# A change to a kernel

A Trainium2 kernel in raw Bass. Each change is traced through the code before it is run; then its result is given, and at the end why.

## The inputs

From the reference program:

~~~python
D_MODEL = 1024
BATCH = 1
SEQ = 512
DEPTH = 1
RET_HEADS = 4
RET_DK = 128
RET_DV = 256
RET_CHUNK = 128
ROPE_BASE = 10000.0
ATT_PATTERNS = ((128, 1), (512, 4), (2048, 16))
ATT_GROUPS = 3
ATT_HEADS_PER_GROUP = 4
ATT_HEADS = ATT_GROUPS * ATT_HEADS_PER_GROUP
ATT_DH = 128
ATT_QBLOCK = 128
REL_BUCKETS = 32
REL_MAX_EXACT = REL_BUCKETS // 2
REL_MAX_DIST = 2048
N_EXPERTS = 32
TOP_K = 4
D_EXPERT = D_MODEL
SWIGLU_LIMIT = 7.0
SWIGLU_ALPHA = 1.702
MOE_BLOCK = 128
EPS = 1e-6
GN_EPS = 1e-5
RET_QK_W = RET_HEADS * RET_DK
RET_V_W = RET_HEADS * RET_DV
ATT_W = ATT_HEADS * ATT_DH
ATT_OUT_W = ATT_HEADS_PER_GROUP * ATT_DH
IN_SPLITS = (RET_QK_W, RET_QK_W, RET_V_W, RET_V_W, ATT_W, ATT_W, ATT_W, D_MODEL, D_MODEL)
IN_W = 9728
MIX_WIDTH = D_MODEL
DA_HEADS = 4
DA_QK_DIM = 64
DA_V_DIM = 2 * DA_QK_DIM
DA_WIDTH = DA_HEADS * DA_V_DIM
GLA_HEADS = 4
GLA_V_DIM = 64
GLA_K_DIM = GLA_V_DIM // 2
GLA_WIDTH = GLA_HEADS * GLA_V_DIM
GLA_GATE_RANK = 16
GLA_GATE_NORM = 16.0
def setup_inputs(seed=0):
    out = dict(first_inputs(seed))
    for name, value in second_inputs(seed + 1).items():
        if name != "x":
            out[name + "_2"] = value
    for name, value in third_inputs(seed + 2).items():
        if name != "x":
            out[name + "_3"] = value
    return out
def setup_inputs(seed=0):
    import zlib
    import numpy as np
    out = dict(_drawn_inputs(seed))
    spreads = {}
    factors = {'b_mlp1': 5.074,
     'b_mlp2': 5.02,
     'rwkv_k_k_3': 6.966,
     'rwkv_ln_w_3': 8.0,
     'rwkv_ln_b_3': 8.0,
     'norm_final_3': 2.692}
    for name, (base, spread) in spreads.items():
        noise = np.random.default_rng([zlib.crc32(name.encode()), seed]).standard_normal(out[name].shape)
        drawn = base * np.exp(spread * noise) if base else spread * noise
        out[name] = jnp.asarray(drawn.astype(out[name].dtype))
    for name, factor in factors.items():
        out[name] = (out[name] * factor).astype(out[name].dtype)
    return out
~~~

## The kernel

This version passes the check below. Parts that the changes do not touch are left out, as marked.

~~~python
import math
from contextlib import ExitStack
from dataclasses import dataclass
from typing import Callable
import numpy as np
import concourse.bass as bass
from concourse import mybir
F32 = mybir.dt.float32
F32R = mybir.dt.float32r
I32 = mybir.dt.int32
ALU = mybir.AluOpType
ACT = mybir.ActivationFunctionType
AX = mybir.AxisListType.X
P = 128
D = 1024
S = 512
NT = S // P
# ... lines 18 to 23 left out
EXPERTS = 32
# ... lines 25 to 54 left out
class Kit:
# ... lines 56 to 60 left out
        self.ident = self.sb(ctx, "identity", [P, P])
        self.ones = self.sb(ctx, "ones", [P, P])
        self.ps = ctx.enter_context(nc.psum_tensor("psum", [P, 8, 512], F32))
# ... lines 64 to 75 left out
        self.loads, self.loads_n = self.sem("loads"), 0
# ... lines 77 to 81 left out
    def sb(self, ctx, name, shape, dt=F32):
        return ctx.enter_context(self.nc.sbuf_tensor(name, shape, dt))
    def gap(self, ctx, name, nbytes, side="left"):
        ctx.enter_context(self.nc.sbuf_tensor(f"{name}_gap", [P, nbytes // 4], F32, side=side))
# ... lines 86 to 146 left out
def linear(K, stage, kind, src, per_unit, act=None, dve=None, act_runs_ahead=2):
# ... lines 148 to 212 left out
class SplitAhead:
    def __init__(self, K, n):
        self.K, self.nc = K, K.nc
# ... lines 216 to 238 left out
    def make_low(self, po, n, place):
        raw, high, low = self.views(n, place)
        po.wait_ge(self.K.rounded, self.number(n, place))
        self.nc.gpsimd.tensor_tensor(low, raw, high.bitcast(F32), ALU.subtract).then_inc(self.K.split, 1)
# ... lines 243 to 261 left out
        K, nc = self.K, self.nc
# ... lines 263 to 281 left out
class SourceAhead(SplitAhead):
# ... lines 283 to 297 left out
    def low(self, ve, i):
        ve.wait_ge(self.a_high, i + 1)
        part = self.part_of(i)
        self.nc.vector.tensor_tensor(part[:, 1, :, :], self.src[:, 2 * i:2 * i + 2, :], part[:, 0, :, :].bitcast(F32),
                                     ALU.subtract).then_inc(self.a_split, 1)
    def products(self, pe):
        K, n, x = self.K, self.first, self.part_of(0)
# ... lines 305 to 313 left out
class SplitWeights(SplitAhead):
    def __init__(self, K, stage, last=None):
# ... lines 316 to 340 left out
    def used(self, ins, place):
# ... lines 342 to 386 left out
def linear_split(K, stage, kind, src, per_unit, act=None, dve=None, act_runs_ahead=2, paired=True, tiles=None,
                 after=None, guests=(), lead=None, parts=None, hold=False, loads=None, onward=None,
                 source=None):
# ... lines 390 to 548 left out
        def scalar(sc, follow=None):
# ... lines 550 to 561 left out
        def vector(ve, follow=None):
# ... lines 563 to 602 left out
class Columns:
    def __init__(self, K, name, vectors, ctx, cols=None):
        self.K, self.vectors, self.at, r = K, vectors, {}, 0
# ... lines 606 to 617 left out
    def pe(self, pe, bank):
        K, r = self.K, self.n
        pe.wait_ge(self.loaded, 16 * len(self.vectors))
        K.nc.tensor.transpose(K.ps[:, bank, 0:r], self.raw[0:r, :], K.ident[0:r, 0:r]).then_inc(self.turned, 1)
# ... lines 622 to 624 left out
class Norm:
    def __init__(self, K, name, ctx, scale, shift, dst=None, pair=None, xn=None, junk=None):
        self.K, self.nc, self.scale, self.shift, self.dst, self.pair = K, K.nc, scale, shift, dst, pair
        self.name, n_ = name, lambda s: K.sem(f"{name}_{s}")
# ... lines 629 to 648 left out
    def act_tiles(self, sc):
# ... lines 650 to 655 left out
        def root(t):
            sc.wait_ge(self.var, t + 1)
            nc.scalar.activation(self.sd[:, t:t + 1], ss[:, 0, t:t + 1], ACT.Sqrt, scale=1.0 / D).then_inc(self.root, 1)
        def scale(t):
# ... lines 660 to 777 left out
class Modulation:
    def __init__(self, K, stage, ctx, c_cols, bias_cols, bias, gates, mods, gains, vector, sections, chunk, part_banks,
                 total_banks):
        self.K, self.nc, self.c, self.bias_cols, self.bias = K, K.nc, c_cols, bias_cols, bias
        self.gates, self.mods, self.gains, self.sections, self.chunk = gates, mods, gains, sections, chunk
        self.part_banks, self.total_banks = part_banks, total_banks
        n_ = lambda s: K.sem(f"{stage}_{s}")
# ... lines 785 to 802 left out
    def act_begin(self, sc):
        self.nc.scalar.activation(self.cv, self.c, ACT.Sigmoid).then_inc(self.sig_done, 1)
    def dve_constants(self, ve):
        K, nc = self.K, self.nc
# ... lines 807 to 819 left out
        K, ahead = self.K, len(self.part_banks)
# ... lines 821 to 842 left out
    def dve_section(self, ve, i):
        K, nc, out, s = self.K, self.nc, self.total(i), self.sections[i]
        sec, half = s // 2, s % 2
        ve.wait_ge(self.summed, i + 1)
        if sec in (2, 5):
            ve.wait_ge(self.loaded, 16 * self.gate_loads)
            gate = self.gates[:, sec // 3, half * 512:(half + 1) * 512]
            nc.vector.tensor_tensor(gate, gate, out, ALU.add).then_inc(self.evac, 1)
            return
        nc.vector.tensor_tensor(self.diag[:, :, :], out.rearrange("p (k q) -> p k q", q=P),
                                K.ident[:, :].unsqueeze(1).to_broadcast([P, 4, P]), ALU.mult).then_inc(self.evac, 1)
# ... lines 854 to 927 left out
        self.K, self.nc, self.gain = K, K.nc, gain
        n_ = lambda s: K.sem(f"{name}_{s}")
# ... lines 930 to 972 left out
def leave_and_enter(K, C, key, C3, dst, pair, xg, tile, bias, lam, M):
    nc = K.nc
    n_ = lambda s: K.sem(f"turnover_{s}")
    first, scaled, second, summed, root, inverted = (
        n_(s) for s in ("first", "scaled", "second", "summed", "root", "inverted"))
    with ExitStack() as ctx:
# ... lines 979 to 983 left out
        with nc.Block() as block:
# ... lines 985 to 995 left out
            def _(sc):
# ... lines 997 to 1010 left out
                nc.scalar.activation(sd[:, :, :], sums[:, :, :], ACT.Sqrt, scale=1.0 / D).then_inc(root, 1)
# ... lines 1012 to 1058 left out
def add_residual(K, stage, src, per_unit, gate=None, norm=None, final=None, guests=(), lead=None, parts=None, loads=None,
                 onward=None, source=None):
    nc = K.nc
    tiles, after = K.sem(f"{stage}_tiles"), norm or final
# ... lines 1063 to 1118 left out
def retention(K, pair, retpair, spare, name, rel, hot, jobs):
# ... lines 1120 to 1126 left out
    with ExitStack() as ctx:
# ... lines 1128 to 1142 left out
        ps = K.ps
        with nc.Block() as block:
# ... lines 1145 to 1205 left out
            def _(sc):
# ... lines 1207 to 1211 left out
                for h in range(RH):
# ... lines 1213 to 1232 left out
                    nc.scalar.activation(sg[:, :, :].rearrange("p t n -> p (t n)"),
                                         ps[:, 6:8, :].rearrange("p t n -> p (t n)"), ACT.Sigmoid).then_inc(g_done, 1)
# ... lines 1235 to 1242 left out
            def _(ve):
                def low_output(h):
                    ve.wait_ge(out_done, h + 1)
                    nc.vector.tensor_tensor(retpair[:, 1, 2 * h:2 * h + 2, :], ps[:, 2:4, :],
                                            retpair[:, 0, 2 * h:2 * h + 2, :].bitcast(F32), ALU.subtract).then_inc(low_done, 1)
# ... lines 1248 to 1294 left out
class BiasTables:
    def __init__(self, K, name, ctx, rel, hot_dram, jobs, heads, bank, room):
        self.K, self.nc, self.rel, self.hot_dram, self.jobs, self.heads = K, K.nc, rel, hot_dram, jobs, heads
        n_ = lambda s: K.sem(f"{name}_{s}")
# ... lines 1299 to 1301 left out
        self.rows = K.nc.dram_tensor(f"{name}_rows", (heads, self.width), F32, kind="Internal").ap()
# ... lines 1303 to 1338 left out
        self.K, self.nc, n_ = K, K.nc, lambda s: K.sem(f"b2_lam_{s}")
# ... lines 1340 to 1354 left out
        K, nc, gq, lv = self.K, self.nc, self.gq, self.lv
# ... lines 1356 to 1364 left out
        K, nc = self.K, self.nc
# ... lines 1366 to 1368 left out
def dilated(K, pair, attT, T0, T12, M):
# ... lines 1370 to 1375 left out
    scale = float(P) ** -0.5
    ps = K.ps
    with ExitStack() as ctx:
# ... lines 1379 to 1388 left out
        with nc.Block() as block:
# ... lines 1390 to 1394 left out
            def _(pe):
# ... lines 1396 to 1404 left out
                def turn_output(u):
# ... lines 1406 to 1408 left out
                    nc.tensor.transpose(ps[:, 7, 0:P], o[:, :], K.ident[:, :]).then_inc(o_turned, 1)
# ... lines 1410 to 1467 left out
            def _(sc):
# ... lines 1469 to 1475 left out
                for h in range(AH):
# ... lines 1477 to 1497 left out
                    for c in range(4):
                        u = 4 * h + c
                        sc.wait_ge(maxed, u + 1)
                        nc.scalar.activation(s[:, u % 2, :], s[:, u % 2, :], ACT.Exp, bias=nm[:, u % 2:u % 2 + 1],
                                             scale=1.0, accum_out=l[:, u % 2:u % 2 + 1]).then_inc(softmax, 1)
# ... lines 1503 to 1518 left out
            def _(ve):
                def soften(u):
# ... lines 1521 to 1524 left out
                    nc.vector.scalar_tensor_tensor(s[:, u % 2, 0:S], ps[:, b, :], scale, T0[:, h, 3 - c:3 - c + S],
                                                   ALU.mult, ALU.add).then_inc(biased, 1)
                    nc.vector.scalar_tensor_tensor(s[:, u % 2, S:], ps[:, b + 1, 0:2 * P], scale, T12[:, h, :],
# ... lines 1528 to 1554 left out
class RouteTables:
    def __init__(self, K, ctx, leave, A, gates):
        right = lambda name, shape, dt=F32: ctx.enter_context(K.nc.sbuf_tensor(f"rt_{name}", shape, dt, side="right"))
        self.K, self.A, self.gates = K, A, gates
# ... lines 1559 to 1565 stand in the diff
        self.b1_high, self.b2_gated, self.b2_high = (K.sem(f"rt_{s}") for s in ("b1_high", "b2_gated", "b2_high"))
    def sp(self, sp):
        K, A = self.K, self.A
        K.load(sp, self.w[:, :, :], A["w_router"][0].rearrange("(k p) e -> p k e", p=P))
# ... lines 1570 to 1575 left out
        K.load(sp, self.slots[:, :], A["k_slots"])
# ... lines 1577 to 1580 left out
    def b1_part(self, i):
        return self.b1[:, :].rearrange("p (a n) -> p a n", n=512)[:, :, 256 * i:256 * i + 256]
    def act_step(self, sc, j, i):
        nc, raw = self.K.nc, self.b1_raw
        if (j, i) == (1, 2):
            sc.wait_ge(self.K.loads, self.K.loads_n)
            nc.scalar.activation(self.b1_part(0), raw[:, :, 0:256], ACT.Copy).then_inc(self.b1_high, 1)
            nc.scalar.activation(self.b1_part(1), raw[:, :, 256:512], ACT.Identity, scale=1.0,
                                 bias=self.K.ones[:, 0:1]).then_inc(self.b1_high, 1)
# ... lines 1590 to 1592 left out
    def dve_step(self, ve, j, i):
        K, nc, raw, slots = self.K, self.K.nc, self.b1_raw, self.slots
        if (j, i) == (1, 2):
            ve.wait_ge(K.loads, K.loads_n)
# ... lines 1597 to 1604 stand in the diff
                                    ALU.subtract)
# ... lines 1606 to 1611 stand in the diff
def route(K, R, mix):
    nc = K.nc
    A = K.A
    logit_done, masked, placed = K.sem("rt_logits"), K.sem("rt_masked"), K.sem("rt_placed")
# ... lines 1616 to 1620 left out
    posm, gate, gsplit, h_rows = mix.posm, mix.gate, mix.gsplit, mix.rows[0]
    X, B, gT, listing = mix.X, mix.B, mix.gT, mix.listing
# ... lines 1623 to 1625 left out
    with ExitStack() as ctx:
# ... lines 1627 to 1631 left out
        mask, before = K.sb(ctx, "rt_mask", [P, NT + 2, E]), K.sb(ctx, "rt_before", [P, NT + 1, E])
# ... lines 1633 to 1644 left out
        with nc.Block() as block:
# ... lines 1646 to 1653 left out
            def _(pe):
# ... lines 1655 to 1675 left out
                nc.tensor.matmul(counts, K.ones[:, :], before[:, :, :], start=False, stop=True).then_inc(placed, 1)
# ... lines 1677 to 1689 left out
                nc.tensor.matmul(listing, K.ones[:, :], spread[:, :, :], start=True, stop=True).then_inc(listed, 1)
# ... lines 1691 to 1697 left out
            def _(sc):
# ... lines 1699 to 1703 left out
                for t in range(NT):
                    if t == 2:
                        X.act_first_high(sc, 3)
                        sc.wait_ge(masked, 1)
                        nc.scalar.activation(gate[:, :, :], lg[:, :, :], ACT.Exp).then_inc(exp_out, 1)
# ... lines 1709 to 1716 left out
            def _(ve):
# ... lines 1718 to 1730 left out
                nc.vector.tensor_copy(B["ps_row"], R.slots[:, 5:6]).then_inc(X.esel, 1)
# ... lines 1732 to 1750 left out
                nc.vector.tensor_tensor(lg[:, :, :], lg[:, :, :], m8[:, :, 0:1].to_broadcast([P, NT, E]),
                                        ALU.subtract).then_inc(masked, 1)
# ... lines 1753 to 1760 left out
                K.dve_link(nc.vector.tensor_tensor(gsplit[:, :, 1, :], g, gsplit[:, :, 0, :].bitcast(F32), ALU.subtract))
                nc.vector.tensor_copy(B["gcol"][:, :, 2:4], gsplit[:, :, 0:2, 0:1].rearrange("p t s a -> p t (s a)").bitcast(F32))\
# ... lines 1763 to 1768 left out
                K.dve_link(nc.vector.tensor_scalar(posm[:, :, :], posm[:, :, :], 1.0, None, ALU.subtract))
                nc.vector.tensor_tensor(B["gcol"][:, :, 0:1], posm[:, :, 0:1], R.from_end[:, :].unsqueeze(2), ALU.subtract)
                nc.vector.tensor_tensor(B["pick"][:, :, :], posm[:, :, 0:1].to_broadcast([P, NT, CAP]),
# ... lines 1772 to 1776 left out
                nc.vector.tensor_tensor_scan(rank[:, :], K.ones[:, 0:E * spans], held[:, :], -1.0, ALU.mult, ALU.add)\
# ... lines 1778 to 1786 left out
                nc.vector.tensor_tensor(spread[:, :, :], K.ident[:, 0:SPILLS].unsqueeze(1).to_broadcast([P, 2, SPILLS]),
# ... lines 1788 to 1794 left out
                K.dve_link(nc.vector.tensor_copy(unit_e[:, :], unit_f[:, :]))
                K.dve_link(nc.vector.tensor_scalar(unit_last[:, :], rank[:, E * spans - 1:], float(EXPERTS), None,
                                                   ALU.add))
HALVES = 6
# ... lines 1799 to 1805 stand in the diff
        n_ = lambda s: K.sem(f"moe_{s}")
        self.used, self.high, self.low = n_("used"), n_("high"), n_("low")
        self.picked, self.placed, self.read, self.staged = n_("picked"), n_("placed"), n_("read"), n_("staged")
# ... lines 1809 to 1815 stand in the diff
        self.landed = [n_(f"landed{i}") for i in range(RING)]
        self.y_stored, self.gathering, self.scattering = n_("y_stored"), n_("gathering"), n_("scattering")
        self.first = K.stream.span["moe"][0]
    def ring_slot(self, chunk):
# ... lines 1820 to 1825 left out
    def act_high(self, sc, u, j):
        chunk = j // 2
        sc.wait_ge(self.landed[self.ring_slot(chunk)], u * 32 + 16 * (chunk // RING + 1))
        sc.wait_ge(self.used, u * PER + (j - HALVES + 1))
# ... lines 1830 to 1833 left out
    def dve_low(self, ve, u, j):
        ve.wait_ge(self.high, u * PER + (j + 2))
        flat = lambda a: a.rearrange("p a n -> p (a n)")
        high = flat(self.B["high"][:, j % HALVES:j % HALVES + 2, :]).bitcast(F32)
        self.nc.vector.tensor_tensor(flat(self.low_of(j, 2)), self.K.ring[:, self.ring_slot(j // 2), :], high,
                                     ALU.subtract).then_inc(self.low, 2)
    def wait_low(self, eng, u, j):
        eng.wait_ge(self.low, u * PER + (j + 1))
    def split(self, part, eng, u, js, ahead):
        for j in js:
            if j < PER:
                part(eng, u, j)
            elif ahead:
                part(eng, u + 1, j - PER)
    def dve_pick(self, ve, v, first=False):
        nc, B = self.nc, self.B
# ... lines 1850 to 1853 left out
        nc.vector.tensor_copy(B["gcol"][:, :, 2:4], B["ps_gate"][:, :, :, bass.ds(e, 1)].rearrange("p t s a -> p t (s a)"))
        nc.vector.scalar_tensor_tensor(B["gcol"][:, :, 0:1], pos, at, B["from_end"].unsqueeze(2), ALU.subtract, ALU.subtract)
        nc.vector.scalar_tensor_tensor(B["pick"][:, :, :], pos.to_broadcast([P, NT, CAP]), at,
                                       B["iota"].unsqueeze(1).to_broadcast([P, NT, CAP]), ALU.subtract, ALU.is_equal)\
            .then_inc(self.picked, 1)
    def dve_stage(self, ve, v, first=False):
        nc, B = self.nc, self.B
# ... lines 1861 to 1867 stand in the diff
        B = self.B
        self.nc.vector.tensor_scalar(B["esel"][:, :], B["ps_row"].to_broadcast([P, CAP]),
                                     B["unit_f"][:, bass.ds(v, 1)], None, ALU.is_equal).then_inc(self.esel, 1)
    def dve_xe_low(self, ve, v):
        B = self.B
        ve.wait_ge(self.xe_high, v + 1)
        flat = lambda part: B["xe"][:, part, :, :].rearrange("p k n -> p (k n)")
        self.nc.vector.tensor_tensor(flat(1), self.K.ps[:, 4:6, :].rearrange("p a n -> p (a n)"),
                                     flat(0).bitcast(F32), ALU.subtract).then_inc(self.xe, 1)
    def dve_y(self, ve, u, m):
        B = self.B
        if m == 0:
            ve.wait_ge(self.scattered, u * 16 + 16)
        ve.wait_ge(self.used, u * PER + (PER - 1 + m))
# ... lines 1882 to 1884 left out
    def dve_unit(self, ve, u, ahead=True):
        nc, B = self.nc, self.B
        def low(*js):
            self.split(self.dve_low, ve, u, js, ahead)
        def low_of_turned(c):
            ve.wait_ge(self.aT_high, u * 4 + (c + 1))
            out = B["aT"][:, :, 2 * c:2 * c + 2, :]
            nc.vector.tensor_tensor(out[:, 1, :, :].rearrange("p a b -> p (a b)"), self.K.ps[:, 3, 0:256],
                                    out[:, 0, :, :].rearrange("p a b -> p (a b)").bitcast(F32), ALU.subtract)\
                .then_inc(self.aT, 1)
        def clamp(c):
            ve.wait_ge(self.used, u * PER + (4 * c + 4))
# ... lines 1897 to 1908 stand in the diff
        low(8)
        multiply(0)
        if ahead:
# ... lines 1912 to 1940 left out
    def pool_gather(self, po, v, first=False):
# ... lines 1942 to 1945 left out
        self.nc.gpsimd.indirect_dma_start(self.B["xg"][:, :], None, self.B["h_rows"],
                                          bass.IndirectOffsetOnAxis(ap=self.B["source"][:, 0:1], axis=0))\
            .then_inc(self.gathered, 16)
    def pool_keep(self, po, u):
# ... lines 1950 to 1952 left out
        self.nc.gpsimd.tensor_copy(self.B["rows"][:, :], self.B["source"][:, :]).then_inc(self.kept, 1)
# ... lines 1954 to 1973 left out
        self.nc.scalar.activation(self.B["xe"][:, 0, :, :].rearrange("p k n -> p (k n)"),
                                  self.K.ps[:, 4:6, :].rearrange("p a n -> p (a n)"), ACT.Copy).then_inc(self.xe_high, 1)
    def act_unit(self, sc, u, ahead=True):
# ... lines 1977 to 2002 stand in the diff
        if ahead:
            self.act_xe(sc, u + 1)
        high(25, 26, 27, 28, 29)
    def pe_place(self, pe, v, first=False):
        nc, B = self.nc, self.B
        out = B["ps_place"]
# ... lines 2009 to 2017 stand in the diff
        for k in range(KD):
            ins = self.nc.tensor.transpose(self.K.ps[:, 4 + k // 4, (k % 4) * P:(k % 4 + 1) * P],
                                           self.B["xg"][:, k * P:(k + 1) * P], self.K.ident[:, :])
        ins.then_inc(self.x_turned, 1)
    def pe_unit(self, pe, u, ahead=True):
        nc, ps, B = self.nc, self.K.ps, self.B
        def turn(c):
            pe.wait_ge(self.act_done, u * 4 + (c + 5))
            pe.wait_ge(self.aT, u * 4 + (c + 4))
            for i in range(2):
                ins = nc.tensor.transpose(ps[:, 3, i * P:(i + 1) * P], B["a"][:, c % 2, i * P:(i + 1) * P],
                                          self.K.ident[:, :])
            ins.then_inc(self.a_turned, 1)
        def product(out, lhs, j, k0, started):
            pe.wait_ge(self.high, u * PER + (j + 1))
# ... lines 2033 to 2041 left out
            ins.then_inc(self.used, 1)
        pe.wait_ge(self.xe, u + 1)
        pe.wait_ge(self.esel, u + 1)
        for c in range(4):
            pe.wait_ge(self.act_done, u * 4 + (c + 3))
            nc.tensor.matmul(ps[:, c % 2, :], B["esel"][:, :], B["b1"][:, c * 512:(c + 1) * 512], start=True, stop=False)
# ... lines 2048 to 2066 left out
class Mixture:
    def __init__(self, K, ctx, R, units, rows, gates_f):
        sb = lambda name, shape, dt=F32: K.sb(ctx, f"moe_{name}", shape, dt)
        lane = lambda i: K.hT[:, i, :].rearrange("p (b n) -> p b n", b=2)
        self.units, self.rows = units, rows
        self.posm, self.gate = sb("posm", [P, NT, EXPERTS]), sb("gate", [P, NT, EXPERTS])
# ... lines 2073 to 2075 left out
        self.listing = table[:, 400:400 + 2 * SPILLS].rearrange("p (i s) -> p i s", i=2)
        B = {"ps_posm": table[:, 0:NT * EXPERTS].rearrange("p (t e) -> p t e", e=EXPERTS),
             "ps_gate": table[:, 128:384].rearrange("p (t s e) -> p t s e", s=2, e=EXPERTS),
# ... lines 2079 to 2086 stand in the diff
             "xe": sb("xe", [P, 2, KD, CAP], F32R),
             "aT": sb("aT", [P, 2, KD, CAP], F32R), "ye": sb("ye", [P, D]),
             "high": sb("high", [P, HALVES, HALF], F32R), "low0": sb("low0", [P, 2, HALF], F32R)}
        self.B, self.X = B, Experts(K, B)
# ... lines 2091 to 2102 left out
def mixture(K, mix):
# ... lines 2104 to 2107 left out
    assert last - first == RING and 12 % RING == 0 and PER % HALVES == 0 and PER % 6 == 0
    after, B, X, y_started, y_complete = SplitAhead(K, last), mix.B, mix.X, mix.y_started, K.sem("moe_y_complete")
    with ExitStack() as ctx:
        B["low1"] = K.sb(ctx, "moe_low1", [P, HALVES - 2, HALF], F32R)
        with nc.Block() as block:
# ... lines 2113 to 2144 left out
            def _(ve):
                n1 = ve.value_load(unit_last[0:1, 0:1], min_val=EXPERTS - 1, max_val=EXPERTS + SPILLS - 1)
                ve.nop().then_inc(X.act_done, 4)
# ... lines 2148 to 2190 left out
def block1(K):
    nc, A = K.nc, K.A
    with ExitStack() as ctx:
        gates = K.sb(ctx, "b1_gates", [P, 2, D])
# ... lines 2195 to 2202 left out
        with nc.sbuf_tensor("b1_merged", [P, KD, S], F32) as merged:
# ... lines 2204 to 2206 left out
            with ExitStack() as mid:
# ... lines 2208 to 2218 left out
                with nc.sbuf_tensor("b1_retpair", [P, 2, KD, S], F32R) as retpair:
# ... lines 2220 to 2224 left out
                with nc.sbuf_tensor("b1_attT", [P, AH, S], F32) as attT:
# ... lines 2226 to 2231 left out
                    with nc.sbuf_tensor("b1_gate_b", [P, KD, S], F32) as gb:
# ... lines 2233 to 2238 left out
                        source = SourceAhead(K, "w_o", merged, pair, 2)
# ... lines 2240 to 2245 left out
        with ExitStack() as mctx:
# ... lines 2247 to 2249 left out
            rows = [nc.dram_tensor(f"moe_{s}_rows", (ROWS, D), F32, kind="Internal").ap() for s in ("h", "y")]
# ... lines 2251 to 2294 left out
DH, DQK, DV = 4, 64, 128
GH, GDK, GDV, GC = 4, 32, 64, 64
# ... lines 2297 to 2321 left out
def group_norm(K, name, view, groups, width, eps, centre=False):
# ... lines 2323 to 2346 left out
def turn_tiles(K, name, sources, dests, scale=None):
# ... lines 2348 to 2365 left out
def diff_attention(K, name, qT, kT, v, TB, neg_lam, a_out, ss, M, G):
    nc, ps = K.nc, K.ps
# ... lines 2368 to 2372 left out
    with ExitStack() as ctx:
# ... lines 2374 to 2381 left out
        with nc.Block() as block:
# ... lines 2383 to 2429 left out
            def _(sc):
                def soften(u):
                    b, n = u % 2, (u % NT + 1) * P
                    sc.wait_ge(maxed, u + 1)
                    for m in range(2):
                        nc.scalar.activation(s[:, b, m, 0:n], s[:, b, m, 0:n], ACT.Exp, bias=nm[:, b, m:m + 1],
                                             scale=1.0, accum_out=l[:, b, m:m + 1]).then_inc(softmax, 1)
# ... lines 2437 to 2489 left out
        self.K = K
        sb = lambda name, shape: ctx.enter_context(K.nc.sbuf_tensor(f"tail_{name}", shape, F32, side="right"))
# ... lines 2492 to 2497 left out
        K, A = self.K, self.K.A
# ... lines 2499 to 2508 left out
def rest_projections(K, pair, rest, glrT, qk, qkT, gq):
    nc, ps = K.nc, K.ps
# ... lines 2511 to 2515 left out
    with ExitStack() as ctx:
# ... lines 2517 to 2521 left out
        with nc.Block() as block:
# ... lines 2523 to 2553 left out
            def _(sc):
# ... lines 2555 to 2569 left out
                for i in range(2 * DH):
                    sc.wait_ge(turned, i + 1)
                    nc.scalar.activation(qkT[:, i // DH, i % DH, :], ps[:, turn_bank[i], :], ACT.Identity,
                                         scale=gq if i < DH else 1.0, bias=0.0).then_inc(copied, 1)
# ... lines 2574 to 2591 left out
def mixture_tail(K, G, glrT, qk, rest, ss, pool_scale, mixedT):
    nc, ps = K.nc, K.ps
    zdone, absd, ln_in, lndone, la_ready, cum, after_ready, expd, decd, qk_ready, turned, qkT_ready, scored, masked = (
        K.sem(f"gla_{n}") for n in "z abs ln_in ln la cum after exp dec qk turned qkT scored masked".split())
# ... lines 2596 to 2604 left out
    with ExitStack() as ctx:
# ... lines 2606 to 2612 left out
        gate = K.sb(ctx, "gla_gate", [P, NT, GH * GDV])
# ... lines 2614 to 2620 left out
        with nc.Block() as block:
# ... lines 2622 to 2717 left out
            def _(sc):
                sc.wait_ge(absd, 1)
                nc.scalar.activation(flat(az), flat(az), ACT.Exp, scale=-1.0).then_inc(ln_in, 1)
# ... lines 2721 to 2726 left out
                nc.scalar.activation(flat(en), ps[:, 1, :], ACT.Exp, scale=-1.0).then_inc(expd, 1)
# ... lines 2728 to 2738 left out
                nc.scalar.activation(flat(gate), flat(gr), ACT.Sigmoid).then_inc(gated, 1)
# ... lines 2740 to 2831 left out
class Later:
    def __init__(self, K, ctx):
# ... lines 2834 to 2838 left out
        right = lambda name, shape: ctx.enter_context(K.nc.sbuf_tensor(f"b3_{name}", shape, F32, side="right"))
        cols = right("cols", [P, sum(v.shape[0] for _, v in vectors) // P])
        self.cols = Columns(K, "b3_cols", vectors, ctx, cols)
        self.gates = K.sb(ctx, "b3_gates", [P, 2, D])
# ... lines 2843 to 2845 left out
def block2(K):
    nc, A = K.nc, K.A
    with ExitStack() as ctx:
        K.later = Later(K, K.later_ctx)
# ... lines 2850 to 2854 left out
        with ExitStack() as mix:
# ... lines 2856 to 2860 left out
            right = mix.enter_context(ExitStack())
# ... lines 2862 to 2895 left out
        with nc.sbuf_tensor("b2_ffT", [P, FFN_T, S], F32) as ffT, ExitStack() as leave:
# ... lines 2897 to 2902 left out
HD = 64
# ... lines 2904 to 2906 left out
RW_T = 4
RW_H = 8
CT = P // RWKV_C
# ... lines 2910 to 2925 left out
class Prepare:
    def __init__(self, K, ctx, keep, feat, col):
        self.K, self.nc, self.feat, self.col = K, K.nc, feat, col
        n_ = lambda s: K.sem(f"rp_{s}")
        self.loaded, self.padded, self.folded, self.tanhd, self.turned, self.vcopied, self.squared = (
            n_(s) for s in ("loaded", "padded", "folded", "tanh", "turned", "vcopied", "squared"))
        self.summed, self.clamped, self.root, self.inverse, self.spread, self.unit = (
            n_(s) for s in ("summed", "clamped", "root", "inverse", "spread", "unit"))
# ... lines 2934 to 2937 left out
        right = lambda name, shape: keep.enter_context(K.nc.sbuf_tensor(f"b3_{name}", shape, F32, side="right"))
# ... lines 2939 to 2973 left out
    def pe_w(self, pe, w2):
        pe.wait_ge(self.tanhd, 1)
        pe.wait_ge(self.widened, 32)
        for c in range(RW_T):
            if c == 3:
                pe.wait_ge(self.clamped, 1)
# ... lines 2980 to 3007 left out
    def act_root(self, sc):
        sc.wait_ge(self.clamped, 1)
        self.nc.scalar.activation(self.rn, self.rn, ACT.Sqrt).then_inc(self.root, 1)
    def act_sigmoids(self, sc):
        nc = self.nc
        nc.scalar.activation(self.sgT[:, :], self.feat[:, 13, :], ACT.Sigmoid)
        for c in range(RW_T):
            sc.wait_ge(self.w_done, c + 1)
            nc.scalar.activation(self.ld[:, c, :], self.bank(c), ACT.Sigmoid, bias=self.one("w0", c)).then_inc(self.w_sig, 1)
        for c in range(RW_T):
            sc.wait_ge(self.a_done, c + 1)
            nc.scalar.activation(self.a[:, c, :], self.bank(c), ACT.Sigmoid, bias=self.one("a0", c)).then_inc(self.a_sig, 1)
# ... lines 3020 to 3022 left out
    def act_exps(self, sc, c):
        sc.wait_ge(self.scanned, c + 1)
        self.nc.scalar.activation(self.ld[:, c, :], self.a[:, c, :], ACT.Exp, scale=DECAY_SCALE).then_inc(self.grown, 1)
        sc.wait_ge(self.grown, c + 1)
        self.nc.scalar.activation(self.a[:, c, :], self.a[:, c, :], ACT.Exp, scale=-DECAY_SCALE).then_inc(self.shrunk, 1)
    def dve_begin(self, ve):
        K, nc = self.K, self.nc
        nc.vector.memset(self.hsel[:, 2:32], 0.0).then_inc(self.padded, 1)
        nc.vector.tensor_scalar(self.omk[:, :], self.col("k_a", RW_T), -1.0, 1.0, ALU.mult, ALU.add)
    def dve_clamp(self, ve):
        ve.wait_ge(self.summed, 1)
        self.nc.vector.tensor_scalar(self.rn, self.K.ps[:, 4, :], 1e-24, None, ALU.max).then_inc(self.clamped, 1)
# ... lines 3035 to 3073 left out
def forget_sums(K, fcols, neg_f, R):
    nc, ps, A = K.nc, K.ps, K.A
    absd, expd, lnd, spread, summed, loaded = (K.sem(f"ff_{n}") for n in "abs exp ln spread sum loaded".split())
    with ExitStack() as ctx:
# ... lines 3078 to 3082 left out
        with nc.Block() as block:
# ... lines 3084 to 3109 left out
            def _(sc):
                R.act_begin(sc)
                sc.wait_ge(absd, 1)
                nc.scalar.activation(az[:, :, :], az[:, :, :], ACT.Exp, scale=-1.0).then_inc(expd, 1)
# ... lines 3114 to 3132 left out
def causal_attention(K, qkT, v, neg_f, y, R):
    nc, ps, A = K.nc, K.ps, K.A
    scores, biased, diag, maxed, softmax, turned, pT_ready, av, stored = (
        K.sem(f"ca_{n}") for n in "scores biased diag maxed softmax turned pT av stored".split())
    U, PLAIN = 4 * NT, 2 * NT
    with ExitStack() as ctx:
# ... lines 3139 to 3144 left out
        with nc.Block() as block:
# ... lines 3146 to 3193 left out
            def _(sc):
                def soften(u):
                    n, b = (u % NT + 1) * P, u % 2
                    sc.wait_ge(maxed, u + 1)
                    for m in range(2):
                        src, scale = (s[:, b, m, 0:n], 1.0) if u < PLAIN else (ps[:, 2 * b + m, 0:n], float(HD) ** -0.5)
                        nc.scalar.activation(s[:, b, m, 0:n], src, ACT.Exp, bias=nm[:, b, m:m + 1],
                                             scale=scale, accum_out=l[:, u % 4, m:m + 1]).then_inc(softmax, 1)
# ... lines 3202 to 3262 left out
def shifted_features(K, pair, feat, mu):
    nc = K.nc
    with nc.sbuf_tensor("rw_prev", [P, 2, 2, S + 1], F32) as prev:
# ... lines 3266 to 3282 left out
def rwkv_scan(K, feat, beta, decay_end, vtok, y, bonus):
    nc, ps, A = K.nc, K.ps, K.A
    n_ = lambda s: K.sem(f"rs_{s}")
    ba_done, ka_done, turned, ba_read, ka_read, t_new, off_ready, xd, x_ready, tx = (
        n_(s) for s in "ba ka turned baread karead tnew off x xready tx".split())
    filled, taken, ud, at_ready, un_ready, corr_done, rt_ready, g_done, g_ready, ch, s_ready, yd, y_ready = (
        n_(s) for s in "fill taken u at un corr rt g gready chain state y yready".split())
    loads0, joining = K.loads_n, n_("joining")
    H, L, C, W = RW_H, len(LEVELS), RWKV_C, CT
# ... lines 3292 to 3297 left out
    with ExitStack() as ctx:
# ... lines 3299 to 3302 left out
        R = K.sb(ctx, "rs_R", [P, NT, H, P])
# ... lines 3304 to 3310 left out
        ident = mask(4 + L)
        eye = id2[:, :].unsqueeze(1).unsqueeze(1).to_broadcast([P, CT, RW_T, HD])
# ... lines 3313 to 3318 left out
        with nc.Block() as block:
# ... lines 3320 to 3488 left out
            def _(ve):
# ... lines 3490 to 3500 left out
                nc.vector.tensor_tensor(TT, ident, TT, ALU.subtract).then_inc(t_new, 1)
# ... lines 3502 to 3526 left out
                for t in range(NT):
                    ve.wait_ge(corr_done, NT)
                    r = rho[:, :, t * P:(t + 1) * P].rearrange("p c (a n) -> p c a n", n=C)
                    nc.vector.tensor_tensor(r, r, ps[:, 0:4, t * P:(t + 1) * P].rearrange("p a (c n) -> p c a n", n=C),
                                            ALU.subtract).then_inc(rt_ready, 1)
                for t in range(NT):
                    ve.wait_ge(g_done, 2 * (t // 2) + 2)
                    nc.vector.tensor_tensor(G[:, t * CT:(t + 1) * CT, :, :], eye,
                                            ps[:, 4:8, (t % 2) * 256:(t % 2) * 256 + 256]
                                            .rearrange("p a (c d) -> p a c d", d=HD), ALU.subtract).then_inc(g_ready, 1)
# ... lines 3537 to 3565 left out
def rwkv_finish(K, y, ya, R, col, out, source):
    nc, ps, A = K.nc, K.ps, K.A
    n_ = lambda s: K.sem(f"rf_{s}")
    loaded, ya_turned, ya_copied, v_turned, v_ready, gate_done = (
        n_(s) for s in ("loaded", "yaturned", "yacopied", "vturned", "vready", "gate"))
    centred, squared, var, root, normed, y_turned, scaled = (
        n_(s) for s in ("centred", "squared", "var", "root", "normed", "yturned", "scaled"))
# ... lines 3573 to 3575 left out
    with ExitStack() as ctx:
        g2 = K.sb(ctx, "rf_g2", [P, 512])
        sq = K.sb(ctx, "rf_sq", [P, NT, 512])
        vT, gate = (K.sb(ctx, f"rf_{s}", [P, RW_T, S]) for s in ("vT", "gate"))
# ... lines 3580 to 3680 left out
def conv_up(K, stage, ctx, pair, cw, ffT):
# ... lines 3682 to 3684 left out
    copied, conv, sig, made = (K.sem(f"cu_{n}") for n in "copied conv sig made".split())
# ... lines 3686 to 3753 left out
def block3(K):
    nc, A = K.nc, K.A
    with ExitStack() as ctx:
        gates, mods, col = K.later.gates, K.later.mods, K.later.col
        ya, ffn = K.sb(ctx, "b3_ya", [P, NT, 512]), ctx.enter_context(ExitStack())
        with ExitStack() as mix:
# ... lines 3760 to 3782 left out
            source = SourceAhead(K, "b3_out", K.hT, pair, 2)
# ... lines 3784 to 3808 left out
def shape_constants():
# ... lines 3810 to 3845 left out
    for win in WINDOWS:
        inside = (f - p >= 0) & (f - p < win)
        eye = (p == f).astype(np.float32)
        head = inside / np.minimum(f + 1, win).astype(np.float32) - eye
        before = ((f + P - p) < win) / np.float32(win)
# ... lines 3851 to 3865 left out
def expert_layout(w1, b1, w2):
    w1 = w1[0].reshape(EXPERTS, 2, 4, P, 4, 256, 2).transpose(0, 4, 1, 3, 2, 6, 5).reshape(EXPERTS, 8, P, SLOT)
    w2 = w2[0].reshape(EXPERTS, 4, 2, P, 2, 512).transpose(0, 1, 3, 4, 2, 5).reshape(EXPERTS, 4, P, SLOT)
    b1 = b1[0].reshape(EXPERTS, 4, 256, 2).transpose(0, 1, 3, 2).reshape(EXPERTS, 2 * D)
# ... lines 3870 to 3877 left out
        K = Kit(nc, ctx, A, out, stream)
# ... lines 3879 to 3908 left out
~~~

## The check

Each version is built for the chip and then run in the instruction-level simulator with its race detector on. The run must end, and the outputs must be finite and agree with the reference within bounds. A version can fail by a data race, a semaphore race, a deadlock, NaN or inf, wrong values, a read of memory that it has not written, or a refusal by the build. The simulator fills memory that was never written with NaN and refuses most reads of bytes that still belong to an earlier tile.

## Change 1, to the kernel above

~~~diff
--- before.py
+++ after.py
@@ -1559,7 +1559,6 @@
         self.w, self.b, self.tri = right("w", [P, KD, EXPERTS]), right("b", [P, EXPERTS]), right("tri", [P, P])
         self.code, self.number = right("code", [P, 2, EXPERTS * (S // CAP - 1)]), right("number", [P, EXPERTS])
         self.iota, self.from_end, self.slots = right("iota", [P, CAP]), right("from_end", [P, NT]), right("slots", [P, 8])
-        self.eye, self.slot_base = right("eye", [P, P], F32R), right("slot_base", [P, 4], F32R)
         self.esel, self.gcol = right("esel", [P, CAP], F32R), right("gcol", [P, NT, 4], F32R)
         self.b1, self.b2 = right("b1", [P, 2 * D], F32R), right("b2", [3 * EXPERTS, D], F32R)
         self.b1_raw, self.b2_raw = K.sb(leave, "rt_b1_raw", [P, 4, 512]), K.sb(leave, "rt_b2_raw", [3 * EXPERTS, D])
@@ -1597,8 +1596,6 @@
             nc.vector.tensor_tensor(self.b2_raw[:, :], self.b2_raw[:, :], self.gates[0:3 * EXPERTS, :], ALU.mult)\
                 .then_inc(self.b2_gated, 1)
             nc.vector.tensor_copy(self.gcol[:, :, 0:2], slots[:, 1:3].unsqueeze(1).to_broadcast([P, NT, 2]))
-            nc.vector.tensor_copy(self.slot_base[:, :], slots[:, 0:4])
-            nc.vector.tensor_copy(self.eye[:, :], K.ident[:, :])
             nc.vector.tensor_scalar(self.esel[:, :], slots[:, 5:6].to_broadcast([P, CAP]), 0.0, None, ALU.is_equal)
             ve.wait_ge(self.b1_high, 2)
             nc.vector.tensor_tensor(self.b1_part(0)[32:64], raw[32:64, :, 0:256], self.b1_part(0)[32:64].bitcast(F32),
@@ -1606,6 +1603,7 @@
             nc.vector.scalar_tensor_tensor(self.b1_part(1)[32:64], raw[32:64, :, 256:512], 1.0,
                                            self.b1_part(1)[32:64].bitcast(F32), ALU.add, ALU.subtract)
         if (j, i) == (2, 0):
+            nc.vector.tensor_scalar(self.gates, self.gates, 1.0 / ALPHA, None, ALU.mult)
             ve.wait_ge(self.b2_high, 1)
             nc.vector.tensor_tensor(self.b2[64:96, :], self.b2_raw[64:96, :], self.b2[64:96, :].bitcast(F32),
                                     ALU.subtract)
@@ -1799,7 +1797,7 @@
 PER = 2 * 12
 ROWS = S + P
 LIMIT, ALPHA = 7.0, 1.702
-SIG_LIMIT = 1.0 / (1.0 + math.exp(-ALPHA * LIMIT))
+GLU_LIMIT = ALPHA * LIMIT / (1.0 + math.exp(-ALPHA * LIMIT))
 class Experts:
     def __init__(self, K, bufs):
         self.K, self.nc, self.B = K, K.nc, bufs
@@ -1809,7 +1807,7 @@
         self.esel = n_("esel")
         self.gathered, self.scattered = K.moe_gathered, K.moe_scattered
         self.x_turned, self.xe_high, self.xe = n_("x_turned"), n_("xe_high"), n_("xe")
-        self.clamped, self.sig, self.act_done = n_("clamped"), n_("sig"), n_("act_done")
+        self.clamped, self.glu, self.act_done = n_("clamped"), n_("glu"), n_("act_done")
         self.kept, self.aimed, self.retired = n_("kept"), n_("aimed"), n_("retired")
         self.a_turned, self.aT_high, self.aT = n_("a_turned"), n_("aT_high"), n_("aT")
         self.y_ready = n_("y_ready")
@@ -1861,7 +1859,8 @@
         ve.wait_ge(self.placed, v + 1)
         if not first:
             ve.wait_ge(self.kept, v)
-        nc.vector.tensor_scalar(B["source"][:, :], B["ps_place"][:, 0:1], -1.0, None, ALU.mult)
+        nc.vector.scalar_tensor_tensor(B["source"][:, :], B["ps_place"][:, 0:1], -1.0, B["slot_base"], ALU.mult,
+                                       ALU.subtract)
         nc.vector.tensor_reduce(B["gate_u"][:, bass.ds(v, 1)], B["ps_place"][:, 2:4], AX, ALU.add)\
             .then_inc(self.staged, 1)
     def dve_esel(self, ve, v):
@@ -1897,12 +1896,9 @@
             nc.vector.tensor_scalar(B["lin"][:, c % 2, :], self.K.ps[:, c % 2, 256:512], 1.0 + LIMIT, 1.0 - LIMIT,
                                     ALU.min, ALU.max).then_inc(self.clamped, 1)
         def multiply(c):
-            ve.wait_ge(self.sig, u * 4 + (c + 1))
-            ve.wait_ge(self.clamped, u * 8 + (2 * c + 1))
-            nc.vector.scalar_tensor_tensor(B["glu"][:, c % 2, :], B["sig"][:, c % 2, :], SIG_LIMIT, B["lin"][:, c % 2, :],
-                                           ALU.min, ALU.mult).then_inc(self.clamped, 1)
-            ve.wait_ge(self.clamped, u * 8 + (2 * c + 2))
-            nc.vector.scalar_tensor_tensor(B["a"][:, c % 2, :], self.K.ps[:, c % 2, 0:256], LIMIT, B["glu"][:, c % 2, :],
+            ve.wait_ge(self.glu, u * 4 + (c + 1))
+            ve.wait_ge(self.clamped, u * 4 + (c + 1))
+            nc.vector.scalar_tensor_tensor(B["a"][:, c % 2, :], B["glu"][:, c % 2, :], GLU_LIMIT, B["lin"][:, c % 2, :],
                                            ALU.min, ALU.mult).then_inc(self.act_done, 1)
         low(6)
         clamp(0)
@@ -1977,26 +1973,26 @@
         nc, B = self.nc, self.B
         def high(*js):
             self.split(self.act_high, sc, u, js, ahead)
-        def sigmoid(c):
-            sc.wait_ge(self.clamped, u * 8 + (2 * c + 1))
+        def gate(c):
+            sc.wait_ge(self.used, u * PER + (4 * c + 4))
             sc.wait_ge(self.act_done, u * 4 + (c + 3))
-            nc.scalar.activation(B["sig"][:, c % 2, :], self.K.ps[:, c % 2, 0:256], ACT.Sigmoid, scale=ALPHA)\
-                .then_inc(self.sig, 1)
+            nc.scalar.activation(B["glu"][:, c % 2, :], self.K.ps[:, c % 2, 0:256], ACT.Silu, scale=ALPHA)\
+                .then_inc(self.glu, 1)
         def turned(c):
             sc.wait_ge(self.a_turned, u * 4 + (c + 5))
             nc.scalar.activation(B["aT"][:, 0, 2 * c:2 * c + 2, :].rearrange("p a b -> p (a b)"),
                                  self.K.ps[:, 3, 0:256], ACT.Copy).then_inc(self.aT_high, 1)
-        nc.scalar.activation(B["unused"], self.K.ones[:, 0:1], ACT.Sigmoid)
+        nc.scalar.activation(B["unused"], self.K.ones[:, 0:1], ACT.Silu)
         high(6, 7, 8, 9)
-        sigmoid(0)
+        gate(0)
         high(10, 11, 12, 13)
-        sigmoid(1)
+        gate(1)
         turned(0)
         high(14, 15, 16, 17)
-        sigmoid(2)
+        gate(2)
         turned(1)
         high(18, 19, 20, 21)
-        sigmoid(3)
+        gate(3)
         turned(2)
         high(22, 23, 24)
         turned(3)
@@ -2009,9 +2005,8 @@
         pe.wait_ge(self.picked, v + 1)
         if not first:
             pe.wait_ge(self.staged, v)
-        nc.tensor.matmul(out, B["eye"][:, :], B["slot_base"][:, :], start=True, stop=False)
         for t in range(NT):
-            ins = nc.tensor.matmul(out, B["pick"][:, t, :], B["gcol"][:, t, :], start=False, stop=(t == NT - 1))
+            ins = nc.tensor.matmul(out, B["pick"][:, t, :], B["gcol"][:, t, :], start=(t == 0), stop=(t == NT - 1))
         ins.then_inc(self.placed, 1)
     def pe_x_turn(self, pe, v):
         pe.wait_ge(self.gathered, v * 16 + 16)
@@ -2079,8 +2074,8 @@
              "ps_row": table[:, 384:385], "ps_place": table[:, 388:392], "from_end": R.from_end[:, :],
              "unit_e": unit_e, "unit_f": unit_f, "unit_at": unit_at, "gates_f": gates_f,
              "h_rows": rows[0], "y_rows": rows[1], "iota": R.iota[:, :],
-             "sig": lane(4), "glu": lane(5), "lin": lane(6), "a": lane(7),
-             "b1": R.b1, "eye": R.eye, "slot_base": R.slot_base, "unused": R.slots[:, 7:8],
+             "glu": lane(5), "lin": lane(6), "a": lane(7),
+             "b1": R.b1, "slot_base": R.slots[:, 0:1], "unused": R.slots[:, 7:8],
              "gate_u": sb("gate_u", [P, EXPERTS + SPILLS + 1]), "gcol": R.gcol,
              "pick": sb("pick", [P, NT, CAP], F32R), "esel": R.esel, "source": sb("source", [P, 1], I32),
              "rows": sb("rows", [P, 1], I32), "target": sb("target", [P, 1], I32), "xg": sb("xg", [P, D]),
~~~

### Trace

1. The hunks in order.
 - RouteTables: the F32R tiles `eye` and `slot_base` go.
 - `dve_step`: their two copies go. At `(2, 0)` an in-place scale of `self.gates` by `1.0 / ALPHA` comes in.
 - `SIG_LIMIT` becomes `GLU_LIMIT`, and semaphore `sig` becomes `glu`.
 - `dve_stage`: `source` now comes from `ps_place` column 0 and `slot_base`.
 - `multiply`: one instruction instead of two, with no PSUM read. `clamped` counts 4 per unit instead of 8.
 - `act_unit`: `sigmoid` becomes `gate`, using Silu into `glu`. Its wait moves from `clamped` to `used`.
 - `pe_place`: the identity matmul goes, and `start` moves to `t == 0`.
 - Mixture: `sig` (lane 4) and `eye` go. `slot_base` becomes `R.slots[:, 0:1]`.

2. Does scaling `gates` spoil the gated b2? At `(1, 2)` the Vector engine reads `self.gates[0:3 * EXPERTS, :]` into `b2_raw` and increments `b2_gated`. The scale comes later on the same strict FIFO queue, at `(2, 0)`. b2 therefore gets the unscaled gates, which is right because b2 never passes through the activation. The write follows an older read on the same engine, with several instructions between them. The operand is SBUF F32, legal for `tensor_scalar`. The last reader of `gates_f`, in `dve_y`, lies in left-out lines. The new factor ALPHA in the activation needs this division there.

3. Is the activation algebra right? Silu(scale·g) gives ALPHA·g·sigmoid(ALPHA·g). `GLU_LIMIT` is 1.702·7·sigmoid(11.914), about 11.914. For g ≤ 7 the value is at most that limit. For g above 7 it exceeds the limit and is cut to it, which equals clamping g at 7. Negative g gives small negative values that `min` leaves alone. The product with `lin` is then ALPHA times the old one, and 1/ALPHA in the gates cancels it. The values agree apart from rounding. Silu is among the functions that the Trainium skill (ScalarE: Activation LUTs) lists.

4. Is the new `source` equal to the old? The old out[0] was base + Σ, and `source` was −(base + Σ). The new one is (Σ·−1) − base, the same number. `ps_place` is the only PSUM input; `slot_base` is SBUF, loaded by `K.load(sp, self.slots[:, :], ...)`, a tile already read as `slots[:, 1:3]` at `(1, 2)`. Column 7, written by ACT as `unused`, is a different 4 bytes. Columns 2 and 3 of the old base went into `gate_u`; the contents of `k_slots` are not printed, so that they are zero cannot be confirmed here.

5. Does dropping the identity matmul leave stale accumulation? With t = 0 `start` is true: the bits are cleared and columns 388:392 are overwritten. Trips 1 and 2 accumulate, and t = 3 has `stop`. The increment of `placed` is still on the last matmul. `pick` and `gcol` are both F32R as before. This closes.

6. Semaphore counts for u = 0. `act_done` starts at 4 from `ve.nop().then_inc(X.act_done, 4)`. `gate(0)` needs 3 and `gate(1)` needs 4, both met. `gate(2)` needs 5, so `multiply(0)` has finished with `glu[0]`. `gate(3)` needs 6. For u = 1, `gate(0)` needs 7, which is `multiply(2)` of u = 0. `multiply(c)` waits `glu` ≥ 4u+c+1 and `clamped` ≥ 4u+c+1, and each is raised once per c: 1, 2, 3, 4, then 5 in the next unit. No old factor 8 remains in the printed lines.

7. Can it hang? Before `gate(0)` ACT issues `high(6, 7, 8, 9)`. DVE's `low(6)` needs `high` 8 and `low(8)` needs 10, both raised before `gate(0)`. `gate(0)` waits for `used` 4, which is PE's work, and no longer for DVE's `clamp(0)`. `multiply(0)` needs `gate(0)`. The edges are weaker than before, so no new cycle appears.

8. Is a PSUM bank rewritten too early? PE starts chunk c in bank c%2 at `act_done` ≥ 4u+c+3, so after `multiply(c-2)`. That instruction has waited for `gate(c-2)` and `clamp(c-2)`, the two PSUM readers, so both are complete. For `a[c%2]`, `turned(0)` waits for `a_turned` 5 before ACT issues `gate(2)`, and `multiply(2)` waits for `gate(2)`. PE's transpose has finished reading by then.

9. What did the removed wait hold? The old `sigmoid(c)` waited `clamped` ≥ 8u+2c+1, which is the completion of `clamp(c)`. Its data did not come from `lin`; it read `ps[:, c % 2, 0:256]`. The wait's effect was to put ACT's read of bank c%2 after DVE's read of `ps[:, c % 2, 256:512]`. The old `multiply` in turn read that bank after `sig`. All readers of the bank were serialized.

10. Does anything order them now? `clamp(c)` waits `used` ≥ 24u+4c+4, and `gate(c)` waits the same value. For u = 0, c = 0 both wait for 4. `act_done` ≥ 3 is already true, and the next DVE wait that names ACT's read is in `multiply(0)`, after `clamp(0)`. Columns 0:256 and 256:512 of F32 are the two 1 KiB halves of one 2 KiB bank, on all 128 partitions. If both engines are parked on `used`, the fourth increment releases both. For c = 2, `used` 12 and `act_done` 5 likewise do not order the two reads of bank 0. The last, c = 3, does the same with bank 1 at 16.

11. Do two reads count? The Trainium skill (PSUM — Partial Sum Buffer) states that a ScalarE read and a VectorE read of one bank and quadrant collide, disjoint columns included, and that colliding reads return wrong data. Nothing in the printed lines keeps the pair apart. Other readers of a shared bank here, such as `dve_xe_low` after `xe_high` and `low_of_turned` after `aT_high`, wait for each other.

12. The arithmetic, counts, buffer reuse and PE order close. The open place is the pair `gate(c)` and `clamp(c)` on bank c%2, unordered in every unit. The forecast is a PSUM bank conflict, with the reservation that both accesses are reads, which a checker might let through.

Verdict before the run: it fails with a data race (chance of passing: 38 in 100).

### Result

The version failed with a data race.

~~~text
RaceCondition: Single-core race (core 0)
WRITE(b1_gates) without proper synchronization with prior op READ(b1_gates) which is DVE instruction #275, but this WRITE is only synchronized with DVE instructions through #274.
Prior Instruction I-5462 : DVE TensorTensor wait:S[loads]>=320 out=[dt.float32@rt_b2_raw_set:[[1024, 96], [1, 1024]]] in=[dt.float32@rt_b2_raw_set:[[1024, 96], [1, 1024]], dt.float32@b1_gates_set+1024:[[2048, 96], [1, 1024]]] op=AluOpType.mult  update:S[rt_b2_gated]++1
Current Instruction I-5468 : DVE TensorScalarPtr out=[dt.float32@b1_gates_set+1024:[[2048, 128], [1, 1024]]] in=[dt.float32@b1_gates_set+1024:[[2048, 128], [1, 1024]], 0.5875440658049353] op0=AluOpType.mult reverse0=False op1=AluOpType.bypass reverse1=False apply_transpose=False is_tensor_scalar_addr=False is_scalar_tensor_tensor=False is_tensor_tensor_scan=False negate_second_output=False 
~~~

## Trying a fix

The message names a write of `b1_gates` by I-5468, the new in-place scale at `(2, 0)`. The prior read is I-5462, DVE instruction #275, the `tensor_tensor` at `(1, 2)` that multiplies `b2_raw` by `self.gates[0:3 * EXPERTS, :]`. The write is synchronized only through #274. The read raises `b2_gated`, but no wait that covers it stands before the write; `ve.wait_ge(self.b2_high, 1)` follows. Queue order, on which step 2 rested, is not completion. The added scale line set this off. A repair needs the read's completion before the write; waiting for `b2_gated` names it directly and rests on no left-out line. Steps 9 to 11 hold another missing order: `gate(c)` and `clamp(c)` read one PSUM bank. Waiting for `clamped` in `gate` supplies it.

~~~diff
--- before.py
+++ after.py
@@ -1604,4 +1604,5 @@
                                            self.b1_part(1)[32:64].bitcast(F32), ALU.add, ALU.subtract)
         if (j, i) == (2, 0):
+            ve.wait_ge(self.b2_gated, 1)
             nc.vector.tensor_scalar(self.gates, self.gates, 1.0 / ALPHA, None, ALU.mult)
             ve.wait_ge(self.b2_high, 1)
@@ -1975,5 +1976,5 @@
             self.split(self.act_high, sc, u, js, ahead)
         def gate(c):
-            sc.wait_ge(self.used, u * PER + (4 * c + 4))
+            sc.wait_ge(self.clamped, u * 4 + (c + 1))
             sc.wait_ge(self.act_done, u * 4 + (c + 3))
             nc.scalar.activation(B["glu"][:, c % 2, :], self.K.ps[:, c % 2, 0:256], ACT.Silu, scale=ALPHA)\
~~~

The single increment of `b2_gated` precedes the new wait on the same queue, so the wait ends and orders the write after #275. In `gate`, `clamped` 4u+c+1 is reached by `clamp(c)`, which itself waits for `used` and stands before `multiply(c)`; no cycle arises. The count is the one `multiply` already uses. What remains is anything the early stop hid: Silu in the simulator, the contents of `k_slots`, or a left-out reader of the scaled gates. A pass is more likely than not. Chance of passing: 76 in 100.

The patched version passed the check.

The run confirms that the build accepts the patched version and that it passes the check in the simulator; it was not run on a chip. The `b2_gated` wait cures the reported fault. The wait on `clamped` takes back one moved wait of the change and gives up the overlap of `gate(c)` with `clamp(c)`. No run tested that hunk alone, so that the check needs it is not proven. That no cycle arises for c = 1 to 3 rested on left-out lines of `dve_unit`, where the later `clamp` and `multiply` calls stand; the run ended, so no deadlock came of it.

## Why change 1 failed

The deciding rule is the checker's, from the message: for these two Vector instructions, the write after the read needs a wait or an explicit drain that covers the read's completion, even though both are on one engine. Before the change the check asked for no such wait here: the scale at `(2, 0)` was absent, and that version passed.

Whether a chip would be harmed is unclear: the VectorE page describes a pipe flush after every op but adds that a next op that is not held starts earlier, and it measures staleness only for a read after a write.

The trace in hindsight. The verdict was right by a wrong cause: steps 9 to 12 forecast the PSUM reads, while the run stopped at the `gates` write. Step 2 had the right pair and closed it falsely: "The write follows an older read on the same engine, with several instructions between them" gives no order that the checker accepts. Step 12 is false with "The open place is the pair `gate(c)` and `clamp(c)`": the `gates` pair was open too, and came first.

The unordered reads of steps 10 and 11 are absent from the patched version, which has ACT wait on `clamped` again. Whether the check would fail there was not run, though the PSUM page calls such reads a collision. The patched version keeps the algebra and the dropped base matmul, so its pass settles step 4's doubt about columns 2 and 3 for this check. Step 2's last reader of `gates_f` rested on left-out lines.

To carry over. When a change adds a write to a buffer that an earlier instruction on the same engine reads, look for a wait that covers that read's completion before the write; queue order did not satisfy this checker.
